# A change to a kernel

A Trainium2 kernel in Tile. Each change is traced through the code before it is run; then its result is given, and at the end why.

## The inputs

From the reference program:

~~~python
D_MODEL = 1024
BATCH = 1
SEQ = 256
DEPTH = 2
N_MIXERS = 4
Q_BLOCK = 128
GATHER_CHUNK = 16
MAX_POS_OFFSET = 4096
MLA_HEADS = 8
MLA_NOPE = 128
MLA_ROPE = 64
MLA_V = 128
MLA_Q_RANK = 256
MLA_KV_RANK = 256
ROPE_BASE = 10000.0
MOBA_HEADS = 8
MOBA_HD = 128
MOBA_BLOCK = 256
MOBA_TOPK = 3
NSA_HEADS = 8
NSA_GROUPS = 2
NSA_HD = 128
NSA_CMP_LEN = 32
NSA_CMP_STRIDE = 16
NSA_SEL_BLOCK = 64
NSA_SEL_TOPN = 16
NSA_WINDOW = 512
NSA_FORCE_BONUS = 100.0
SB_HEADS = 8
SB_HD = 128
D_FF = 2816
CONV_W = 3
LN_EPS = 1e-5
RMS_EPS = 1e-6
NEG = -1e30
TINY = 1e-30
DEEPNORM_ALPHA = (2 * DEPTH) ** 0.25
DEEPNORM_BETA = (8 * DEPTH) ** -0.25
kernel_name = 'hybrid_mla_moba_nsa_stickbreaking_trunk'
~~~

The reference program's inputs, by name, type and shape:

~~~text
x: float32 [1, 256, 1024]
c: float32 [1, 1024]
positions: int32 [1, 256]
mod_w: float32 [2, 1024, 6144]
mod_b: float32 [2, 6144]
ln_g: float32 [2, 2, 1024]
ln_b: float32 [2, 2, 1024]
ffn_w_in: float32 [2, 1024, 5632]
ffn_conv_w: float32 [2, 3, 2816]
ffn_conv_b: float32 [2, 2816]
ffn_w_out: float32 [2, 2816, 1024]
mla_w_in: float32 [1, 1024, 576]
mla_q_norm: float32 [1, 256]
mla_w_uq: float32 [1, 256, 1536]
mla_kv_norm: float32 [1, 256]
mla_w_ukv: float32 [1, 256, 2048]
mla_w_o: float32 [1, 1024, 1024]
moba_w_in: float32 [1, 1024, 3072]
moba_w_o: float32 [1, 1024, 1024]
nsa_w_in: float32 [0, 1024, 2584]
nsa_cmp_pos: float32 [0, 2, 32, 128]
nsa_cmp_w1: float32 [0, 2, 4096, 128]
nsa_cmp_w2: float32 [0, 2, 128, 128]
nsa_w_o: float32 [0, 1024, 1024]
sb_w_in: float32 [0, 1024, 3072]
sb_w_o: float32 [0, 1024, 1024]
~~~

## The kernel

This version passes the check below. Parts that the changes do not touch are left out, as marked.

~~~python
import math
from collections import deque
from contextlib import ExitStack
import concourse.bass as bass
import concourse.tile as tile
from concourse import mybir
from concourse.masks import make_identity
from concourse._compat import with_exitstack
F32 = mybir.dt.float32
F32R = mybir.dt.float32r
BF16 = mybir.dt.bfloat16
I32 = mybir.dt.int32
AF = mybir.ActivationFunctionType
ALU = mybir.AluOpType
PSUM = bass.MemoryType.PSUM
P = 128
D = 1024
S = 256
NJ = D // P
H = 8
DFF = 2816
NF = DFF // P
ALPHA = math.sqrt(2.0)
LN_EPS = 1e-5
RMS_EPS = 1e-6
ROPE_BASE = 10000.0
MASKED = -1e30
FAR = 1e38
MLA_SCALE = 192.0 ** -0.5
MOBA_SCALE = 128.0 ** -0.5
SLOPES = [2.0 ** -(h + 1) for h in range(H)]
INV_2PI = 1.0 / (2.0 * math.pi)
MAGIC = 12582912.0
# ... lines 34 to 36 left out
PI_SAFE = 3.1415925
OFF_MODB = 0
OFF_LNG = 96
OFF_LNB = 128
OFF_CW = 160
OFF_CB = OFF_CW + 2 * 3 * NF
OFF_QN = OFF_CB + 2 * NF
OFF_KN = OFF_QN + 2
NPAR = OFF_KN + 2
class InOrder:
    def __init__(self, tc, engine):
        self.tc, self.engine, self.last = tc, engine, None
    def __getattr__(self, name):
        f = getattr(self.engine, name)
        def call(*args, **kw):
            b = f(*args, **kw)
            if self.last is not None:
                self.tc.add_manual_dep(
                    b.ins, self.last.name,
                    mybir.DependencyInfo(mybir.DependencyClass.NoSync, mybir.DependencyReason.DATA),
                    reason="issue order")
            self.last = b.ins
            return b
        return call
@with_exitstack
def trunk_kernel(ctx: ExitStack, tc: tile.TileContext, xT, c_col, pos_row, pos_col, par, cst, mod,
                 w_mla_in, w_uqn, w_uqr, w_uk, w_uv, w_mla_o, w_qk, w_v, w_moba_o, w_f1, w_f2, out):
    nc = tc.nc
    V, A, T, Q = (InOrder(tc, e) for e in (nc.vector, nc.scalar, nc.tensor, nc.sync))
    G = nc.gpsimd
    RAWS = 4
    PIECES = 7
    HALF = 1024
    FINE = 512
    one = ctx.enter_context(tc.tile_pool(name="one", bufs=1))
    raws = ctx.enter_context(tc.tile_pool(name="raws", bufs=RAWS))
    wts = ctx.enter_context(tc.tile_pool(name="wts", bufs=PIECES))
    act = ctx.enter_context(tc.tile_pool(name="act", bufs=2))
    tmp = ctx.enter_context(tc.tile_pool(name="tmp", bufs=2))
    psy = ctx.enter_context(tc.tile_pool(name="psy", bufs=5, space=PSUM))
    psm = ctx.enter_context(tc.tile_pool(name="psm", bufs=3, space=PSUM))
    def table(func, ready):
        d = tmp.tile([P, 1], F32, name="tab", tag="tab")
        A.activation(d[0:1], ready[0:1, 0:1], func)
    modc2 = one.tile([P, 2, 6, 2, NJ], F32, name="modc2")
    modc = one.tile([P, 2, 6, NJ], F32, name="modc")
    cb = one.tile([P, NJ, P], F32, name="cb")
    cbf = cb.rearrange("p j n -> p (j n)")
    units = []
    for li in range(2):
        for a, b in ((1, 0), (2, 2), (4, 3), (5, 5)):
            if a == b:
                units += [(li, a, 2 * k, a, 2 * k + 1) for k in range(4)]
            else:
                units += [(li, a, j, b, j) for j in range(NJ)]
    def mod_quarter(u, raw, n):
        li, p0, j0, p1, j1 = units[u]
        k, b = n // 2, n % 2
        pp, jj = ((p0, j0), (p1, j1))[k]
        junk = tmp.tile([P, 512], BF16, name="junk", tag="junk")
        hs = slice(b * 512, (b + 1) * 512)
        V.scalar_tensor_tensor(junk, raw[:, k * D + b * 512:k * D + (b + 1) * 512], 1.0, cbf[:, hs],
                               op0=ALU.mult, op1=ALU.mult, accum_out=modc2[:, li, pp, b, jj:jj + 1])
        if n < 3:
            return
        if (li, p0) == (0, 1):
            for pp in (p0, p1):
                V.tensor_add(modc[:, li, pp, j0:j0 + 1], modc2[:, li, pp, 0, j0:j0 + 1],
                             modc2[:, li, pp, 1, j0:j0 + 1])
        elif j1 == NJ - 1:
            for pp in sorted({p0, p1}):
                V.tensor_add(modc[:, li, pp], modc2[:, li, pp, 0], modc2[:, li, pp, 1])
    class Load:
        def __init__(self, src, unit=None):
            self.src, self.unit, self.raw, self.wh, self.wl = src, unit, None, [None, None], [None, None]
    loads = []
    issued = [0]
    vq, aq = deque(), deque()
    def plan_weight(src):
        ld = Load(src)
        loads.append(ld)
        i = len(loads) - 1
        for p in range(2):
            aq.append((i, p))
            for b in range(HALF // FINE):
                vq.append((i, p, b))
        return ld
    next_unit = [0]
    def plan_mod(n=1):
        for _ in range(n):
            u = next_unit[0]
            next_unit[0] += 1
            loads.append(Load(mod[u], u))
            for k in range(4):
                vq.append((len(loads) - 1, 0, k))
    def issue(upto):
        while issued[0] < len(loads) and issued[0] <= upto:
            ld = loads[issued[0]]
            ld.raw = raws.tile([P, 2 * HALF], F32, name="raw", tag="raw")
            Q.dma_start(ld.raw, ld.src)
            issued[0] += 1
    AHEAD = 2
    def ahead():
        done = set(aq)
        return len({x[:2] for x in vq if loads[x[0]].unit is None and x[:2] not in done})
    def split_hi(n=1):
        for _ in range(n):
            if not aq or ahead() >= AHEAD:
                return
            i, p = aq.popleft()
            issue(i + RAWS - 1)
            ld = loads[i]
            ld.wh[p] = wts.tile([P, HALF], F32R, name="wh", tag="wh")
            ld.wl[p] = wts.tile([P, HALF], F32R, name="wl", tag="wl")
            A.copy(ld.wh[p], ld.raw[:, p * HALF:(p + 1) * HALF])
    def fill(n=1):
        for _ in range(n):
            if not vq:
                return
            i, p, b = vq.popleft()
            ld = loads[i]
            if ld.unit is not None:
                issue(i + RAWS - 1)
                mod_quarter(ld.unit, ld.raw, b)
                continue
            if aq and aq[0] == (i, p):
                split_hi()
            if b == 0:
                split_hi()
            o = b * FINE
            V.tensor_sub(ld.wl[p][:, o:o + FINE], ld.raw[:, p * HALF + o:p * HALF + o + FINE],
                         ld.wh[p][:, o:o + FINE].bitcast(F32))
    def todo(ld, p=1):
        i = loads.index(ld)
        last = 3 if ld.unit is not None else HALF // FINE - 1
        return sum(1 for x in vq if x <= (i, 0 if ld.unit is not None else p, last))
    def need(ld, p=1):
        fill(todo(ld, p))
    def mm3(ps, wh, wl, xh, xl, start, stop):
        T.matmul(ps, wh, xh, start=start, stop=False)
        T.matmul(ps, wl, xh, start=False, stop=False)
        T.matmul(ps, wh, xl, start=False, stop=stop)
    cc = one.tile([P, NJ], F32, name="cc")
    Q.dma_start(cc, c_col)
    plan_mod(1)
    issue(0)
    par_sb = one.tile([P, NPAR], F32, name="par_sb")
    Q.dma_start(par_sb, par)
    def modb(li, pp, j0=0, j1=NJ):
        o = OFF_MODB + (li * 6 + pp) * NJ
        return par_sb[:, o + j0:o + j1]
    def lng(li, k):
        o = OFF_LNG + (li * 2 + k) * NJ
        return par_sb[:, o:o + NJ]
    def lnb(li, k):
        o = OFF_LNB + (li * 2 + k) * NJ
        return par_sb[:, o:o + NJ]
    r = one.tile([P, NJ, S], F32, name="r")
    z = one.tile([P, NJ, S], F32, name="z")
# ... lines 196 to 198 left out
    def load_in(k):
        iraw[k] = raws.tile([P, 2, 576], F32, name="iraw", tag="raw")
        Q.dma_start(iraw[k], w_mla_in[k])
    load_in(0)
    posi = tmp.tile([P, S], I32, name="posi", tag="t")
    posci = one.tile([P, 2], I32, name="posci")
    cst_sb = one.tile([P, 2], F32, name="cst_sb")
    ident = one.tile([P, P], F32, name="ident")
    make_identity(nc, ident)
    eps_ln = one.tile([P, 1], F32, name="eps_ln")
    G.memset(eps_ln, LN_EPS)
    eps_rms = one.tile([P, 1], F32, name="eps_rms")
    G.memset(eps_rms, RMS_EPS)
    meanw = one.tile([P, P], F32, name="meanw")
    G.memset(meanw, 1.0 / D)
    meanr = one.tile([P, P], F32, name="meanr")
    G.memset(meanr, 1.0 / 256)
    swap = one.tile([P, P], F32, name="swap")
# ... lines 217 to 220 left out
    mask = one.tile([P, 384], F32, name="mask")
# ... lines 222 to 225 left out
    ce = one.tile([P, NJ], F32, name="ce")
    A.activation(ce, cc, AF.Exp, scale=-1.0)
    V.tensor_scalar(ce, ce, 1.0, None, op0=ALU.add)
    V.reciprocal(ce, ce)
    V.tensor_mul(ce, ce, cc)
    for hf in range(2):
        ps = psm.tile([P, 4, P], F32, name="cps", tag="mm")
# ... lines 233 to 235 left out
    hin = act.tile([P, NJ, S], F32, name="hin", tag="hh")
    cqp = psy.tile([P, 2, S], F32, name="cqp", tag="y")
    ckp = psy.tile([P, 2, S], F32, name="ckp", tag="y")
    krp = psy.tile([P, S], F32, name="krp", tag="y")
    gb0 = one.tile([P, 2, NJ], F32, name="gb0")
    mb1 = one.tile([P, NJ], F32, name="mb1")
    sin_t = one.tile([P, S], F32, name="sin_t")
    cos_t = one.tile([P, S], F32, name="cos_t")
    posb = one.tile([P, S], F32, name="posb")
    posc = one.tile([P, 2], F32, name="posc")
    def rotary():
        ang = tmp.tile([P, S], F32, name="ang", tag="g")
        V.tensor_copy(posb, posi)
        V.tensor_copy(posc, posci)
        V.tensor_scalar(ang, posb, cst_sb[:, 0:1], None, op0=ALU.mult)
        for dst, turn, quarter in ((sin_t, 0.0, 0.0), (cos_t, 0.25, math.pi / 2)):
            n = tmp.tile([P, S], F32, name="n", tag="t")
            V.tensor_scalar(n, ang, INV_2PI, turn, op0=ALU.mult, op1=ALU.add)
            V.tensor_scalar(n, n, MAGIC, None, op0=ALU.add)
            V.tensor_scalar(n, n, MAGIC, None, op0=ALU.subtract)
            V.scalar_tensor_tensor(dst, n, -PI2_A, ang, op0=ALU.mult, op1=ALU.add)
            V.scalar_tensor_tensor(dst, n, -PI2_B, dst, op0=ALU.mult, op1=ALU.add)
            V.scalar_tensor_tensor(dst, n, -PI2_C, dst, op0=ALU.mult, op1=ALU.add)
            if quarter:
                V.tensor_scalar(dst, dst, quarter, None, op0=ALU.add)
            V.tensor_scalar(dst, dst, PI_SAFE, -PI_SAFE, op0=ALU.min, op1=ALU.max)
            A.activation(dst, dst, AF.Sin)
        V.tensor_scalar(sin_t, sin_t, cst_sb[:, 1:2], None, op0=ALU.mult)
        table(AF.Abs_reciprocal_sqrt, sin_t)
    wuqr = act.tile([P, 2, 512], F32, name="wuqr", tag="k", bufs=1)
    wuqn = act.tile([P, 2, D], F32, name="wuqn", tag="v", bufs=1)
    lat = act.tile([P, 4, S], F32, name="lat", tag="hl")
    wuk = act.tile([P, 2, D], F32, name="wuk", tag="hh")
    wuv = act.tile([P, 2, D], F32, name="wuv", tag="hl")
    for j in range(NJ):
        if j + 1 < NJ:
            plan_mod(1)
            issue(j + 1)
        if j == 0:
            Q.dma_start(posi, pos_row.to_broadcast([P, S]))
            Q.dma_start(cst_sb, cst)
            Q.dma_start(posci, pos_col)
        if j == 1:
            Q.dma_start(z[:, 4:8], xT[:, 4:8])
        if j % 2 == 0 and j < NJ - 2:
            load_in(j // 2 + 1)
        if j == NJ - 2:
            Q.dma_start(wuqr, w_uqr)
            Q.dma_start(wuqn, w_uqn)
        k = j % 2
        raw = iraw[j // 2]
        if k == 0:
            krw = tmp.tile([P, 2, 2, 64], F32, name="krw", tag="krw", bufs=1)
            G.tensor_copy(krw, raw[:, :, 512:576].unsqueeze(2).to_broadcast([P, 2, 2, 64]))
        fill(4)
        if j == 0:
            V.tensor_scalar(mb1, modb(0, 1), 1.0, None, op0=ALU.add)
        V.tensor_add(gb0[:, 0, j:j + 1], modc[:, 0, 1, j:j + 1], mb1[:, j:j + 1])
        V.tensor_add(gb0[:, 1, j:j + 1], modc[:, 0, 0, j:j + 1], modb(0, 0, j, j + 1))
        A.activation(hin[:, j], z[:, j], AF.Identity, scale=gb0[:, 0, j:j + 1], bias=gb0[:, 1, j:j + 1])
        A.mul(r[:, j], z[:, j], ALPHA)
        for i in range(5):
            ps = cqp[:, i] if i < 2 else (ckp[:, i - 2] if i < 4 else krp)
            w = raw[:, k, i * P:(i + 1) * P] if i < 4 else krw[:, k].rearrange("p a b -> p (a b)")
            T.matmul(ps, w, hin[:, j], start=(j == 0 and i in (0, 2, 4)), stop=(j == NJ - 1 and i in (1, 3, 4)))
        if j == 2:
            rotary()
    def rsqrt(dst, v, eps, then=None, between=None):
        n = dst.shape[1]
        tg = "y" if n > 2 else "ys"
        y = tmp.tile([P, n], F32, name="y", tag=tg)
        y2 = tmp.tile([P, n], F32, name="y2", tag=tg)
        A.activation(y, v, AF.Abs_reciprocal_sqrt, bias=eps, scale=1.0)
        if then is not None:
            table(then, y)
        if between is not None:
            between()
        V.tensor_mul(y2, y, y)
        V.scalar_tensor_tensor(y2, v, eps, y2, op0=ALU.add, op1=ALU.mult)
        V.tensor_scalar(y2, y2, -0.5, 1.5, op0=ALU.mult, op1=ALU.add)
        V.tensor_mul(dst, y, y2)
    CUTS = ((0, P), (P, 384))
    class Head:
        def __init__(self, h, qk, v, oh, ol):
            self.h, self.qk, self.v, self.oh, self.ol = h, qk, v, oh, ol
        def scores(self):
            self.ps = ps = psy.tile([P, 384], F32, name="sps", tag="y")
            for i, (q, k) in enumerate(self.qk):
                T.matmul(ps[:, 0:P], q[:, 0:P], k[:, 0:P], start=(i == 0), stop=False)
                T.matmul(ps[:, P:384], q[:, P:S], k, start=False, stop=(i == len(self.qk) - 1))
        def softmax(self, bias, scale=None):
            ps = self.ps
            self.p = s = zf[:, (self.h % 5) * 384:(self.h % 5 + 1) * 384]
            st = tmp.tile([P, 8], F32, name="st", tag="st", bufs=4)
            for i, (a, b) in enumerate(CUTS):
                V.tensor_tensor_reduce(s[:, a:b], ps[:, a:b], bias[:, a:b],
                                       1.0 if scale is None else scale[:, i:i + 1], -3e38,
                                       op0=ALU.add, op1=ALU.max, accum_out=st[:, i:i + 1])
            V.tensor_scalar(st[:, 2:4], st[:, 0:2], -1.0, None, op0=ALU.mult)
            for i, (a, b) in enumerate(CUTS):
                A.activation(s[:, a:b], s[:, a:b], AF.Exp, bias=st[:, 2 + i:3 + i], scale=1.0,
                             accum_out=st[:, 4 + i:5 + i])
            self.st = st
        def normalise(self):
            st, s = self.st, self.p
            V.reciprocal(st[:, 6:8], st[:, 4:6])
            for i, (a, b) in enumerate(CUTS):
                V.tensor_scalar(s[:, a:b], s[:, a:b], st[:, 6 + i:7 + i], None, op0=ALU.mult)
        def turn(self):
            tp = psy.tile([P, 384], F32, name="tps", tag="y")
            for i in range(3):
                T.transpose(tp[:, i * P:(i + 1) * P], self.p[:, i * P:(i + 1) * P], ident)
            self.pT = tmp.tile([P, 384], F32, name="pT", tag="pT", bufs=2)
            A.copy(self.pT, tp)
        def weigh(self):
            v, pT, h = self.v, self.pT, self.h
            self.po = po = psy.tile([P, S], F32, name="po", tag="y")
            T.matmul(po, v[:, 0], pT[:, 0:S], start=True, stop=False)
            T.matmul(po[:, P:S], v[:, 1], pT[:, S:384], start=False, stop=True)
            A.copy(self.oh[:, h], po)
        def rest(self):
            V.tensor_sub(self.ol[:, self.h], self.po, self.oh[:, self.h].bitcast(F32))
    class Norm:
        def __init__(self, li, k):
            self.li, self.k = li, k
        def begin(self):
            self.gate = one.tile([P, NJ], F32, name="gate", tag="gate", bufs=2)
            pp = 2 if self.k == 0 else 5
            V.tensor_add(self.gate, modc[:, self.li, pp], modb(self.li, pp))
            self.acc = tmp.tile([P, 2, S], F32, name="acc", tag="acc", bufs=1)
        def chunks(self, js, pss, between=None):
            acc, sqs = self.acc, {}
            for j, ps in zip(js, pss):
                V.scalar_tensor_tensor(z[:, j], ps, self.gate[:, j:j + 1], r[:, j], op0=ALU.mult, op1=ALU.add)
                if j:
                    sqs[j] = tmp.tile([P, S], F32, name="sq", tag="sq")
                A.activation(sqs[j] if j else acc[:, 1], z[:, j], AF.Square)
            if between is not None:
                between()
            for j in js:
                if 0 < j < NJ - 1:
                    V.tensor_add(acc[:, 0], z[:, 0] if j == 1 else acc[:, 0], z[:, j])
            for j in js:
                if 0 < j < NJ - 1:
                    V.tensor_add(acc[:, 1], acc[:, 1], sqs[j])
                if j == NJ - 2:
                    self.st = psm.tile([P, 2, S], F32, name="stp", tag="mm")
                if j == NJ - 1:
                    T.matmul(self.st[:, 0], meanw, acc[:, 0], start=True, stop=False)
                    T.matmul(self.st[:, 1], meanw, acc[:, 1], start=False, stop=False)
                    T.matmul(self.st[:, 0], meanw, z[:, j], start=False, stop=False)
                    T.matmul(self.st[:, 1], meanw, sqs[j], start=False, stop=True)
        def columns(self):
            li, k = self.li, self.k
            s_, t_, l2 = (4, 3, li) if k == 0 else (1, 0, li + 1)
            self.cols = cols = one.tile([P, 4, NJ], F32, name="cols", tag="cols", bufs=2)
            V.tensor_add(cols[:, 0], modc[:, l2, s_], modb(l2, s_))
            V.tensor_scalar(cols[:, 0], cols[:, 0], 1.0, None, op0=ALU.add)
            V.tensor_mul(cols[:, 1], cols[:, 0], lnb(li, k))
            V.tensor_add(cols[:, 1], cols[:, 1], modc[:, l2, t_])
            V.tensor_add(cols[:, 1], cols[:, 1], modb(l2, t_))
            V.tensor_mul(cols[:, 0], cols[:, 0], lng(li, k))
            V.tensor_scalar(cols[:, 2], lng(li, k), ALPHA, None, op0=ALU.mult)
            V.tensor_scalar(cols[:, 3], lnb(li, k), ALPHA, None, op0=ALU.mult)
        def centre(self, js):
            for j in js:
                V.tensor_sub(z[:, j], z[:, j], self.st[:, 0])
        def scale(self, then):
            m2 = tmp.tile([P, S], F32, name="m2", tag="m2", bufs=1)
            self.rstd = tmp.tile([P, S], F32, name="rstd", tag="rstd", bufs=1)
            A.activation(m2, self.st[:, 0], AF.Square)
            self.centre((0, 1))
            V.scalar_tensor_tensor(m2, m2, -1.0, self.st[:, 1], op0=ALU.mult, op1=ALU.add)
            rsqrt(self.rstd, m2, eps_ln, then, lambda: self.centre((2,)))
        def next_input(self):
            cols = self.cols
            nh = act.tile([P, NJ, S], F32R, name="nh", tag="hh")
            nl = act.tile([P, NJ, S], F32R, name="nl", tag="hl")
# ... lines 414 to 416 left out
            for j in range(NJ):
                V.tensor_mul(z[:, j], z[:, j], self.rstd)
                A.activation(nh[:, j], z[:, j], AF.Identity, bias=cols[:, 1, j:j + 1], scale=cols[:, 0, j:j + 1])
                t = tmp.tile([P, S], F32, name="t", tag="t")
# ... lines 421 to 426 left out
        def residual(self, j):
            A.activation(r[:, j], z[:, j], AF.Identity, bias=self.cols[:, 3, j:j + 1], scale=self.cols[:, 2, j:j + 1])
# ... lines 429 to 444 left out
    class OutProj:
        def __init__(self, tiles, oh, ol, norm):
            self.tiles, self.oh, self.ol, self.norm, self.ps = tiles, oh, ol, norm, {}
        def piece(self, i, p):
            ld = self.tiles[i]
            need(ld, p)
            if i not in self.ps:
                if i < 3:
                    ps = psy.tile([P, 2, S], F32, name="wops", tag="y")
                    self.ps[i] = [ps[:, 0], ps[:, 1]]
                else:
                    self.ps[i] = [psy.tile([P, S], F32, name="wops", tag="y") for _ in range(2)]
            wh = ld.wh[p].rearrange("p (h n) -> p h n", h=4)
            wl = ld.wl[p].rearrange("p (h n) -> p h n", h=4)
            for c in range(2):
                cs = slice(c * P, (c + 1) * P)
                for h in range(4):
                    mm3(self.ps[i][c], wh[:, h, cs], wl[:, h, cs], self.oh[:, 4 * p + h], self.ol[:, 4 * p + h],
                        start=(p == 0 and h == 0 and (c == 0 or i == 3)),
                        stop=(p == 1 and h == 3 and (c == 1 or i == 3)))
        def sums(self, i, between=None):
            if i < 3:
                self.norm.chunks((2 * i, 2 * i + 1), self.ps[i], between)
            else:
                self.norm.chunks((6,), self.ps[i][:1])
                self.norm.chunks((7,), self.ps[i][1:])
    class Ffn:
        LAG = 3
        TAIL = 4
        def __init__(self, li, mods):
            self.li = li
            self.w1, self.w2 = {}, {}
            for f in range(NF):
                self.w1[f] = plan_weight(w_f1[li, f])
                if f >= self.LAG and (f - self.LAG) % 2 == 0:
                    self.w2[(f - self.LAG) // 2] = plan_weight(w_f2[li, (f - self.LAG) // 2])
                plan_mod(mods.get(f, 0))
            self.w2[NF // 2 - 1] = plan_weight(w_f2[li, NF // 2 - 1])
        def target(self, f):
            g = f - self.LAG
            if g >= 0 and g % 2 == 0:
                return self.w2[g // 2], 0
            if g >= 0 and f % 2 == 0 and f - 1 >= self.LAG and False:
                return self.w2[g // 2], 1
            return self.w1[f], 1
        def inproj(self, fs, arrive=None, step=None):
            ps = [psm.tile([P, 2, S], F32, name="abps", tag="mm") for _ in fs]
# ... lines 492 to 504 left out
        def outproj(self, f, ds):
            ld = self.w2[f // 2]
            need(ld, f % 2)
            wh, wl = ld.wh[f % 2], ld.wl[f % 2]
            for d in ds:
                mm3(self.y(d), wh[:, d * P:(d + 1) * P], wl[:, d * P:(d + 1) * P],
                    self.gh[:, f % 8], self.gl[:, f % 8], start=(f == 0 and (d % 2 == 0 or d == 7)),
                    stop=(f == NF - 1 and (d % 2 == 1 or d == 6)))
        def y(self, d):
            return self.yb[d // 2][:, d % 2] if d < 6 else self.yb[d - 3]
        def post(self, f, ps, n):
# ... lines 516 to 519 left out
            t1 = tmp.tile([P, S], F32, name="t1", tag="t")
# ... lines 521 to 532 left out
            g = tmp.tile([P, S], F32, name="g", tag="g")
# ... lines 534 to 540 left out
        def run(self, before, norm):
            LAG, TAIL = self.LAG, self.TAIL
            arrive = before.next_input()
            ps = None
            self.hh = self.hl = None
            def first():
                for j in arrive:
                    self.hh, self.hl = before.out
                    yield j
            self.yb = None
            ps = self.inproj((0, 1), first())
            self.yb = [psy.tile([P, 2, S], F32, name="ffy", tag="y") for _ in range(3)]
            self.yb += [psy.tile([P, S], F32, name="ffy", tag="y") for _ in range(2)]
            self.gh = act.tile([P, NJ, S], F32R, name="gh", tag="hh")
            self.gl = act.tile([P, NJ, S], F32R, name="gl", tag="hl")
# ... lines 556 to 559 left out
            for f in range(2, NF):
                ps = self.inproj((f,))[0]
                n = todo(*self.target(f + 1)) if f + 1 < NF else todo(self.w2[NF // 2 - 1], 1)
                n = self.post(*waiting, n) if waiting is not None else n
                for j in range(max(0, 2 * (f - 3)), min(NJ, 2 * (f - 2))):
                    before.residual(j)
                fill(n)
                waiting = f, ps
                if f >= LAG and f - LAG < NF - TAIL:
                    self.outproj(f - LAG, range(8))
            self.post(*waiting, 0)
            done = NF - TAIL
            norm.begin()
            for d in range(4):
                for ff in range(done, NF - 1):
                    self.outproj(ff, [d])
            for d in (0, 2):
# ... lines 577 to 589 left out
    Q.dma_start(wuk, w_uk)
    plan_mod(1)
    issue(9)
    Q.dma_start(wuv, w_uv)
    plan_mod(2)
    for i in range(4):
        wo_loads.append(plan_weight(w_mla_o[i]))
        plan_mod(2)
    ffn0 = Ffn(0, {f: 1 for f in range(4, 20)})
    for i in range(2):
        A.activation(lat[:, i], cqp[:, i], AF.Identity, scale=par_sb[:, OFF_QN + i:OFF_QN + i + 1])
    rkp = psm.tile([P, S], F32, name="rkp", tag="mm")
    def low_rank(w, base, b0):
        ps = psm.tile([P, 2, S], F32, name="lrp", tag="mm")
        for b in range(2):
            for k in range(2):
                o = (b0 + b) * P
                T.matmul(ps[:, b], w[:, k, o:o + P], lat[:, base + k], start=(b == 0 and k == 0),
                         stop=(b == 1 and k == 1))
        return ps
    def rope_mul(src):
        n = src.shape[1]
        m = tmp.tile([P, 2, 2, S], F32, name="rm", tag="rm", bufs=1)
        V.tensor_mul(m[:, 0, 0:n], src, cos_t.unsqueeze(1).to_broadcast([P, n, S]))
        V.tensor_mul(m[:, 1, 0:n], src, sin_t.unsqueeze(1).to_broadcast([P, n, S]))
        return m
    def rope_add(dst, m):
        n = dst.shape[1]
        ps = psm.tile([P, n, S], F32, name="swp", tag="mm")
        T.matmul(ps, ident, m[:, 0, 0:n], start=True, stop=False)
        T.matmul(ps, swap, m[:, 1, 0:n], start=False, stop=True)
        A.copy(dst, ps)
    q = act.tile([P, H, S], F32, name="q", tag="q", bufs=1)
    qr = act.tile([P, 4, S], F32, name="qr", tag="qr", bufs=1)
    kr = one.tile([P, 1, S], F32, name="kr")
    rk = tmp.tile([P, S], F32, name="rk", tag="rstd", bufs=1)
    rq = one.tile([P, 2], F32, name="rq")
    sqk = [tmp.tile([P, S], F32, name="sq", tag="sq") for _ in range(2)]
    for i in range(2):
        A.activation(sqk[i], ckp[:, i], AF.Square)
    mk = rope_mul(krp.unsqueeze(1))
    psr = low_rank(wuqr, 0, 0)
    for i in range(2):
        T.matmul(rkp, meanr, sqk[i], start=(i == 0), stop=(i == 1))
    rope_add(kr, mk)
    rsqrt(rk, rkp, eps_rms)
    for i in range(2):
        V.scalar_tensor_tensor(lat[:, 2 + i], ckp[:, i], par_sb[:, OFF_KN + i:OFF_KN + i + 1], rk,
                               op0=ALU.mult, op1=ALU.mult)
    m0 = rope_mul(psr)
    psr = low_rank(wuqr, 0, 2)
    sqq = [tmp.tile([P, S], F32, name="sq", tag="sq") for _ in range(2)]
    for i in range(2):
        A.activation(sqq[i], cqp[:, i], AF.Square)
    rope_add(qr[:, 0:2], m0)
    m1 = rope_mul(psr)
    rqp = psm.tile([P, 2], F32, name="rqp", tag="mm")
    for i in range(2):
        for t_ in range(2):
            T.matmul(rqp[:, t_:t_ + 1], sqq[i][:, t_ * P:(t_ + 1) * P], meanr[:, 0:1], start=(i == 0 and t_ == 0),
                     stop=(i == 1 and t_ == 1))
    for h in range(0, H, 2):
        A.copy(q[:, h:h + 2], low_rank(wuqn, 0, h))
        if h == 0:
            rsqrt(rq, rqp, eps_rms, AF.Exp)
            V.tensor_scalar(rq, rq, MLA_SCALE, None, op0=ALU.mult)
            rope_add(qr[:, 2:4], m1)
        fill(3)
    kk = act.tile([P, H, S], F32, name="kk", tag="k", bufs=1)
    for h in range(0, H, 2):
        A.copy(kk[:, h:h + 2], low_rank(wuk, 2, h))
        fill(3)
    v = act.tile([P, 2, D], F32, name="v", tag="v", bufs=1)
    oh = act.tile([P, NJ, S], F32R, name="oh", tag="hh")
    ol = act.tile([P, NJ, S], F32R, name="ol", tag="hl")
    heads = []
    for h in range(H):
        po = (h % 2) * 64
        heads.append(Head(h, [(q[:, h], kk[:, h]), (qr[po:po + 64, h // 2], kr[po:po + 64, 0])],
                          v[:, :, h * P:(h + 1) * P], oh, ol))
    heads[0].scores()
# ... lines 671 to 673 left out
    for hf in range(2):
        for t_ in range(2):
            ps = psm.tile([P, 512], F32, name="vps", tag="mm")
            for k in range(2):
                T.matmul(ps, lat[:, 2 + k, t_ * P:(t_ + 1) * P], wuv[:, k, hf * 512:(hf + 1) * 512],
                         start=(k == 0), stop=(k == 1))
            A.copy(v[:, t_, hf * 512:(hf + 1) * 512], ps)
            if t_ == 0 and hf == 0:
                heads[0].normalise()
                heads[1].normalise()
            fill(2)
    norm = Norm(0, 0)
    proj = OutProj(wo_loads, oh, ol, norm)
    for h in range(2, H + 3):
        if h < H:
            heads[h].scores()
            heads[h].softmax(mask, rq)
        if h < H + 2:
            heads[h - 2].turn()
        if h >= 3:
            heads[h - 3].weigh()
        if h < H:
            fill(1)
            heads[h].normalise()
        elif h < H + 2:
            proj.piece(h - H, 0)
        if h >= 3:
            heads[h - 3].rest()
        fill(1)
    table(AF.Abs_reciprocal_sqrt, heads[7].pT)
    norm.begin()
    for i in range(4):
        if i >= 2:
            proj.piece(i, 0)
        proj.piece(i, 1)
        proj.sums(i, (lambda: fill(3)) if i < 3 else None)
        if i < 3:
            fill(3)
    norm.columns()
    before, norm = norm, Norm(0, 1)
    need(ffn0.w1[1], 0)
    qk_loads, v_loads = [], []
    ffn0.run(before, norm)
    for hp in range(4):
        v_loads.append(plan_weight(w_v[hp]))
        for i in range(2):
            qk_loads.append(plan_weight(w_qk[2 * hp + i]))
        plan_mod(2)
    wo_loads = [plan_weight(w_moba_o[i]) for i in range(4)]
    ffn1 = Ffn(1, {f: 1 for f in range(4, 8)})
    norm.columns()
    dist = one.tile([P, 384], F32, name="dist")
# ... lines 726 to 731 left out
    before, norm = norm, Norm(1, 0)
    arrive = before.next_input()
    q = act.tile([P, H, S], F32, name="q", tag="q", bufs=1)
    kk = act.tile([P, H, S], F32, name="kk", tag="k", bufs=1)
    v = act.tile([P, 2, D], F32, name="v", tag="v", bufs=1)
    hh = hl = None
    def vmm(ps, ld, j):
        need(ld, j // 4)
        wh, wl = ld.wh[j // 4], ld.wl[j // 4]
        o = (j % 4) * S
        for t_ in range(2):
            ts = slice(t_ * P, (t_ + 1) * P)
            T.matmul(ps[:, t_], hh[:, j, ts], wh[:, o:o + S], start=(j == 0 and t_ == 0), stop=False)
            T.matmul(ps[:, t_], hh[:, j, ts], wl[:, o:o + S], start=False, stop=False)
            T.matmul(ps[:, t_], hl[:, j, ts], wh[:, o:o + S], start=False, stop=(j == NJ - 1 and t_ == 1))
    def qmm(ps, ld, j):
        need(ld, j // 4)
        wh, wl = ld.wh[j // 4], ld.wl[j // 4]
        for c in range(2):
            o = (j % 4) * S + c * P
            mm3(ps[:, c], wh[:, o:o + P], wl[:, o:o + P], hh[:, j], hl[:, j],
                start=(j == 0 and c == 0), stop=(j == NJ - 1 and c == 1))
    def v_out(hp, ps):
        A.copy(v[:, :, hp * S:(hp + 1) * S], ps)
    def qk_out(h, ps):
        A.mul(q[:, h], ps[:, 0], MOBA_SCALE)
        A.copy(kk[:, h], ps[:, 1])
    biases = {}
    def make_bias(h):
        biases[h] = tmp.tile([P, 384], F32, name="bias", tag="bias")
        A.mul(biases[h], dist, -SLOPES[h])
    ps3 = [psm.tile([P, 2, S], F32, name="pps", tag="mm") for _ in range(2)]
    ps3.append(psy.tile([P, 2, S], F32, name="pps", tag="y"))
# ... lines 765 to 770 left out
    for _ in arrive:
        pass
    oh = act.tile([P, NJ, S], F32R, name="oh", tag="hh")
    ol = act.tile([P, NJ, S], F32R, name="ol", tag="hl")
# ... lines 775 to 779 left out
    proj = OutProj(wo_loads, oh, ol, norm)
    def project(mm, ld, fills):
        ps = psm.tile([P, 2, S], F32, name="pps", tag="mm")
        for j in range(NJ):
            mm(ps, ld, j)
        fill(fills)
        return ps
    for j in range(NJ):
        before.residual(j)
    for hp in range(1, 4):
        a, b = heads[2 * hp - 2], heads[2 * hp - 1]
        a.scores()
        fill(3)
        make_bias(2 * hp - 1)
        ps = project(vmm, v_loads[hp], 0)
        a.softmax(biases[2 * hp - 2])
        fill(3)
        a.normalise()
        fill(2)
# ... lines 799 to 802 left out
        ps = project(qmm, qk_loads[2 * hp], 0)
        b.softmax(biases[2 * hp - 1])
        fill(3)
        b.normalise()
        fill(4)
# ... lines 808 to 810 left out
        ps = project(qmm, qk_loads[2 * hp + 1], 0)
        a.rest()
        fill(6)
# ... lines 814 to 819 left out
    a.softmax(biases[6])
    proj.piece(0, 0)
    a.normalise()
    b.scores()
# ... lines 824 to 829 left out
    a.rest()
    table(AF.Abs_reciprocal_sqrt, b.pT)
    proj.piece(2, 0)
    b.weigh()
    b.rest()
    norm.begin()
    for i in range(4):
        if i >= 3:
            proj.piece(i, 0)
        proj.piece(i, 1)
        proj.sums(i, (lambda: fill(2)) if i < 3 else None)
        if i < 3:
            fill(2)
    norm.columns()
    before, norm = norm, Norm(1, 1)
    need(ffn1.w1[1], 0)
    ffn1.run(before, norm)
    norm.output()
def kernel(**inputs):
# ... lines 849 to 852 left out
    def cols(v):
        return np.moveaxis(v.reshape(v.shape[:-1] + (v.shape[-1] // P, P)), -1, 0).reshape(P, -1)
    def ktile(w, n):
        k, m = w.shape
        return w.reshape(k // P, P, m // n, n).transpose(2, 1, 0, 3)
# ... lines 858 to 860 left out
    mods = []
    for li in range(2):
# ... lines 863 to 870 left out
    def kmaj(w):
        w = w.reshape(2, P, -1)
        return w.transpose(1, 0, 2).reshape(P, -1)
# ... lines 874 to 877 left out
    cst = np.stack([np.tile(freq, 4), np.tile(np.repeat(np.array([1.0, -1.0], np.float32), 32), 2)], axis=1)
# ... lines 879 to 903 left out
    for k, v in feeds.items():
        arrays[f"in_{k}_dram"] = v
        args[k] = nc.dram_tensor(f"in_{k}_dram", v.shape, mybir.dt.from_np(v.dtype), kind="ExternalInput").ap()
    args["out"] = nc.dram_tensor("out_0_dram", (P, NJ, S), F32, kind="ExternalOutput").ap()
# ... lines 908 to 913 left out
~~~

## The check

Each version is built for the chip and then run in the instruction-level simulator with its race detector on. The run must end, and the outputs must be finite and agree with the reference within bounds. A version can fail by a data race, a semaphore race, a deadlock, NaN or inf, wrong values, a read of memory that it has not written, or a refusal by the build. The simulator fills memory that was never written with NaN and refuses most reads of bytes that still belong to an earlier tile. Tile gives a tile its slot at its first write; tiles of one tag take their slots in the order in which the code first writes them, while other ready work may be reordered; a deadlock over slots is found when the kernel is built.

## Change 1, to the kernel above

~~~diff
--- before.py
+++ after.py
@@ -67,7 +67,6 @@
     RAWS = 4
     PIECES = 7
     HALF = 1024
-    FINE = 512
     one = ctx.enter_context(tc.tile_pool(name="one", bufs=1))
     raws = ctx.enter_context(tc.tile_pool(name="raws", bufs=RAWS))
     wts = ctx.enter_context(tc.tile_pool(name="wts", bufs=PIECES))
@@ -78,7 +77,6 @@
     def table(func, ready):
         d = tmp.tile([P, 1], F32, name="tab", tag="tab")
         A.activation(d[0:1], ready[0:1, 0:1], func)
-    modc2 = one.tile([P, 2, 6, 2, NJ], F32, name="modc2")
     modc = one.tile([P, 2, 6, NJ], F32, name="modc")
     cb = one.tile([P, NJ, P], F32, name="cb")
     cbf = cb.rearrange("p j n -> p (j n)")
@@ -89,37 +87,24 @@
                 units += [(li, a, 2 * k, a, 2 * k + 1) for k in range(4)]
             else:
                 units += [(li, a, j, b, j) for j in range(NJ)]
-    def mod_quarter(u, raw, n):
+    def mod_half(u, raw, n):
         li, p0, j0, p1, j1 = units[u]
-        k, b = n // 2, n % 2
-        pp, jj = ((p0, j0), (p1, j1))[k]
-        junk = tmp.tile([P, 512], BF16, name="junk", tag="junk")
-        hs = slice(b * 512, (b + 1) * 512)
-        V.scalar_tensor_tensor(junk, raw[:, k * D + b * 512:k * D + (b + 1) * 512], 1.0, cbf[:, hs],
-                               op0=ALU.mult, op1=ALU.mult, accum_out=modc2[:, li, pp, b, jj:jj + 1])
-        if n < 3:
-            return
-        if (li, p0) == (0, 1):
-            for pp in (p0, p1):
-                V.tensor_add(modc[:, li, pp, j0:j0 + 1], modc2[:, li, pp, 0, j0:j0 + 1],
-                             modc2[:, li, pp, 1, j0:j0 + 1])
-        elif j1 == NJ - 1:
-            for pp in sorted({p0, p1}):
-                V.tensor_add(modc[:, li, pp], modc2[:, li, pp, 0], modc2[:, li, pp, 1])
+        pp, jj = ((p0, j0), (p1, j1))[n]
+        junk = tmp.tile([P, D], BF16, name="junk", tag="junk", bufs=1)
+        V.scalar_tensor_tensor(junk, raw[:, n * D:(n + 1) * D], 1.0, cbf, op0=ALU.mult, op1=ALU.mult,
+                               accum_out=modc[:, li, pp, jj:jj + 1])
     class Load:
         def __init__(self, src, unit=None):
             self.src, self.unit, self.raw, self.wh, self.wl = src, unit, None, [None, None], [None, None]
     loads = []
     issued = [0]
-    vq, aq = deque(), deque()
+    vq, aq, mq = deque(), deque(), deque()
     def plan_weight(src):
         ld = Load(src)
         loads.append(ld)
-        i = len(loads) - 1
         for p in range(2):
-            aq.append((i, p))
-            for b in range(HALF // FINE):
-                vq.append((i, p, b))
+            aq.append((len(loads) - 1, p))
+            vq.append((len(loads) - 1, p))
         return ld
     next_unit = [0]
     def plan_mod(n=1):
@@ -127,24 +112,24 @@
             u = next_unit[0]
             next_unit[0] += 1
             loads.append(Load(mod[u], u))
-            for k in range(4):
-                vq.append((len(loads) - 1, 0, k))
+            for k in range(2):
+                mq.append((len(loads) - 1, k))
     def issue(upto):
         while issued[0] < len(loads) and issued[0] <= upto:
             ld = loads[issued[0]]
             ld.raw = raws.tile([P, 2 * HALF], F32, name="raw", tag="raw")
             Q.dma_start(ld.raw, ld.src)
             issued[0] += 1
+    def issue_ahead():
+        first = min([x[0][0] for x in (vq, mq) if x], default=len(loads))
+        issue(first + RAWS - 1)
     AHEAD = 2
-    def ahead():
-        done = set(aq)
-        return len({x[:2] for x in vq if loads[x[0]].unit is None and x[:2] not in done})
     def split_hi(n=1):
         for _ in range(n):
-            if not aq or ahead() >= AHEAD:
+            if not aq or len(vq) - len(aq) >= AHEAD:
                 return
             i, p = aq.popleft()
-            issue(i + RAWS - 1)
+            issue(i)
             ld = loads[i]
             ld.wh[p] = wts.tile([P, HALF], F32R, name="wh", tag="wh")
             ld.wl[p] = wts.tile([P, HALF], F32R, name="wl", tag="wl")
@@ -153,23 +138,24 @@
         for _ in range(n):
             if not vq:
                 return
-            i, p, b = vq.popleft()
-            ld = loads[i]
-            if ld.unit is not None:
-                issue(i + RAWS - 1)
-                mod_quarter(ld.unit, ld.raw, b)
-                continue
+            i, p = vq[0]
             if aq and aq[0] == (i, p):
                 split_hi()
-            if b == 0:
-                split_hi()
-            o = b * FINE
-            V.tensor_sub(ld.wl[p][:, o:o + FINE], ld.raw[:, p * HALF + o:p * HALF + o + FINE],
-                         ld.wh[p][:, o:o + FINE].bitcast(F32))
+            vq.popleft()
+            split_hi()
+            ld = loads[i]
+            V.tensor_sub(ld.wl[p], ld.raw[:, p * HALF:(p + 1) * HALF], ld.wh[p].bitcast(F32))
+            issue_ahead()
+    def mods(n=1):
+        for _ in range(n):
+            if not mq:
+                return
+            i, k = mq.popleft()
+            issue(i)
+            mod_half(loads[i].unit, loads[i].raw, k)
+            issue_ahead()
     def todo(ld, p=1):
-        i = loads.index(ld)
-        last = 3 if ld.unit is not None else HALF // FINE - 1
-        return sum(1 for x in vq if x <= (i, 0 if ld.unit is not None else p, last))
+        return sum(1 for x in vq if x <= (loads.index(ld), p))
     def need(ld, p=1):
         fill(todo(ld, p))
     def mm3(ps, wh, wl, xh, xl, start, stop):
@@ -287,7 +273,7 @@
         if k == 0:
             krw = tmp.tile([P, 2, 2, 64], F32, name="krw", tag="krw", bufs=1)
             G.tensor_copy(krw, raw[:, :, 512:576].unsqueeze(2).to_broadcast([P, 2, 2, 64]))
-        fill(4)
+        mods(2)
         if j == 0:
             V.tensor_scalar(mb1, modb(0, 1), 1.0, None, op0=ALU.add)
         V.tensor_add(gb0[:, 0, j:j + 1], modc[:, 0, 1, j:j + 1], mb1[:, j:j + 1])
@@ -471,14 +457,14 @@
     class Ffn:
         LAG = 3
         TAIL = 4
-        def __init__(self, li, mods):
+        def __init__(self, li, units):
             self.li = li
             self.w1, self.w2 = {}, {}
             for f in range(NF):
                 self.w1[f] = plan_weight(w_f1[li, f])
                 if f >= self.LAG and (f - self.LAG) % 2 == 0:
                     self.w2[(f - self.LAG) // 2] = plan_weight(w_f2[li, (f - self.LAG) // 2])
-                plan_mod(mods.get(f, 0))
+                plan_mod(units.get(f, 0))
             self.w2[NF // 2 - 1] = plan_weight(w_f2[li, NF // 2 - 1])
         def target(self, f):
             g = f - self.LAG
@@ -564,6 +550,7 @@
                 for j in range(max(0, 2 * (f - 3)), min(NJ, 2 * (f - 2))):
                     before.residual(j)
                 fill(n)
+                mods(2 if f >= 4 else 0)
                 waiting = f, ps
                 if f >= LAG and f - LAG < NF - TAIL:
                     self.outproj(f - LAG, range(8))
@@ -654,11 +641,11 @@
             rsqrt(rq, rqp, eps_rms, AF.Exp)
             V.tensor_scalar(rq, rq, MLA_SCALE, None, op0=ALU.mult)
             rope_add(qr[:, 2:4], m1)
-        fill(3)
+        mods(1)
     kk = act.tile([P, H, S], F32, name="kk", tag="k", bufs=1)
     for h in range(0, H, 2):
         A.copy(kk[:, h:h + 2], low_rank(wuk, 2, h))
-        fill(3)
+        mods(1)
     v = act.tile([P, 2, D], F32, name="v", tag="v", bufs=1)
     oh = act.tile([P, NJ, S], F32R, name="oh", tag="hh")
     ol = act.tile([P, NJ, S], F32R, name="ol", tag="hl")
@@ -681,7 +668,8 @@
             if t_ == 0 and hf == 0:
                 heads[0].normalise()
                 heads[1].normalise()
-            fill(2)
+            mods(1)
+            fill(1)
     norm = Norm(0, 0)
     proj = OutProj(wo_loads, oh, ol, norm)
     for h in range(2, H + 3):
@@ -693,22 +681,20 @@
         if h >= 3:
             heads[h - 3].weigh()
         if h < H:
-            fill(1)
+            mods(1)
             heads[h].normalise()
         elif h < H + 2:
             proj.piece(h - H, 0)
         if h >= 3:
             heads[h - 3].rest()
-        fill(1)
     table(AF.Abs_reciprocal_sqrt, heads[7].pT)
     norm.begin()
     for i in range(4):
         if i >= 2:
             proj.piece(i, 0)
         proj.piece(i, 1)
-        proj.sums(i, (lambda: fill(3)) if i < 3 else None)
-        if i < 3:
-            fill(3)
+        proj.sums(i, (lambda: mods(2)) if i < 3 else None)
+        mods(1 if i < 3 else 0)
     norm.columns()
     before, norm = norm, Norm(0, 1)
     need(ffn0.w1[1], 0)
@@ -789,28 +775,28 @@
     for hp in range(1, 4):
         a, b = heads[2 * hp - 2], heads[2 * hp - 1]
         a.scores()
-        fill(3)
         make_bias(2 * hp - 1)
         ps = project(vmm, v_loads[hp], 0)
         a.softmax(biases[2 * hp - 2])
-        fill(3)
+        fill(2)
         a.normalise()
-        fill(2)
+        mods(1)
         v_out(hp, ps)
         b.scores()
         a.turn()
         make_bias(2 * hp)
         ps = project(qmm, qk_loads[2 * hp], 0)
         b.softmax(biases[2 * hp - 1])
-        fill(3)
+        fill(2)
         b.normalise()
-        fill(4)
+        mods(2)
         qk_out(2 * hp, ps)
         a.weigh()
         b.turn()
         ps = project(qmm, qk_loads[2 * hp + 1], 0)
         a.rest()
-        fill(6)
+        fill(2)
+        mods(2)
         b.weigh()
         qk_out(2 * hp + 1, ps)
         b.rest()
@@ -837,9 +823,7 @@
         if i >= 3:
             proj.piece(i, 0)
         proj.piece(i, 1)
-        proj.sums(i, (lambda: fill(2)) if i < 3 else None)
-        if i < 3:
-            fill(2)
+        proj.sums(i, (lambda: (fill(2), mods(1))) if i < 3 else None)
     norm.columns()
     before, norm = norm, Norm(1, 1)
     need(ffn1.w1[1], 0)
~~~

### Trace

1. The diff, hunk by hunk.
   - `FINE` and `modc2` (one pool, 768 bytes per partition) are removed.
   - `mod_quarter` becomes `mod_half`: `junk` is [P, 1024] BF16 with one buffer, and `accum_out` goes straight into `modc`.
   - A third queue `mq` holds two halves per modulation unit. `vq` holds one entry per weight half.
   - `issue_ahead` is new, `split_hi` calls `issue(i)`, `fill` subtracts 1024 columns, and `mods` is new. All touch tag "raw" (4 slots), and `split_hi` and `fill` also "wh"/"wl" (7 each).
   - `todo` is simplified, and the `Ffn` parameter is renamed `units`.
   - Call sites: `fill(4)` becomes `mods(2)` in the input loop. `Ffn.run` gains `mods(2 if f >= 4 else 0)`. The q, kk, v, head, sums and MoBA loops get new mixtures of `mods` and `fill`.

2. Operands and space. `junk` takes 1024 x 2 = 2048 bytes once, where it took 1024 bytes twice, so the space is the same, and `modc2` gives back 768. `cbf` is [P, 1024] F32 and `raw[:, n*D:(n+1)*D]` has the same shape. The whole-half subtraction has two 1024-column SBUF operands. Shapes and memories fit.

3. Is every `modc` column written before it is read in the input loop? Loads 0..7 are units 0..7, pairing parts 1 and 0 at column j. Trip j=0 runs halves (0,0) and (0,1), which write `modc[:,0,1,0]` and `modc[:,0,0,0]`. Trip 7 does the same for column 7. The `gb0` additions follow on the same engine, and Tile adds the waits. This closes.

4. Load numbers after the loop. `units` has 2 x (8+4+8+4) = 48 entries. Printed plans give 8 + 1 + 2 + 8 + 16 + 8 + 4 = 47, and `issue(9)` suggests one more `plan_mod(1)` among the left-out lines. More than one is excluded, because `units[u]` and the passing code allow only 48. Taking that extra one:
   - loads 8..11 are M (modulation);
   - 12 W, 13-14 M, 15 W, 16-17 M, 18 W, 19-20 M, 21 W, 22-23 M;
   - Ffn0: 24, 25, 26 W (f=0..2), 27 and 28 W (f=3 and its w2), 29 W (f=4), 30 M.

   Exactly 12 units, or 24 halves, lie between the input loop and load 30. Without the extra one there are 22.

5. Does `norm.begin` for layer 0 see part 2, and `norm.columns` parts 4 and 3? The q loop gives 4 halves, kk 4, v 4, and heads h=2..7 give 6, so 18 come before `norm.begin`. Part 2 is units 8..11, which need 8. The sums loop gives `mods(2)` and `mods(1)` for i=0,1,2, so 9 more and 27 in all. Parts 4 and 3 end at half 24. Both reads follow their writes.

6. The same count raises a question: 27 halves are asked for and only 24 precede Ffn0's weights. What do halves 25 to 27 touch? The weight side has to be followed first.

7. Weight queue in the v loop, one `fill(1)` per trip.
   - Trip 1: `mods` takes (13,0). `fill` splits (12,0), then (12,1), and subtracts (12,0).
   - Trip 2: `mods` takes (13,1). `fill` splits (15,0) and subtracts (12,1). `issue_ahead` has first=14 and issues up to 17.
   - Trip 3: subtracts (15,0). Trip 4: subtracts (15,1), splits (18,0) and issues up to 19.

   Afterwards `vq[0]=(18,0)` and the front of `mq` is 16. The left-out lines after `heads[0].scores()` are not touched by the diff; they could not hold a `mods` call, and three lines are far from the many fills needed to alter what follows.

8. Head loop. No `fill` remains except through `need`. Six halves consume loads 16, 17 and 19. `proj.piece(0,0)` and `proj.piece(1,0)` need loads 12 and 15, already subtracted, so `todo` is 0. Now `vq[0]=(18,0)`, `mq[0]=(20,0)`, and issuing has reached 21.

9. Sums, i=0: halves (20,0), (20,1), (22,0). The last calls `issue(22)` while 18 is unread by V. Is this a deadlock? Under strict rotation it would be, since 22 would take 18's slot. Slots come from a free pool, however, and 19 and 20 are finished. Live tiles are 18, 21 and 22, which fit in four. i=1: halves (22,1), (23,0), (23,1), with live 18, 21 and 23. This also fits.

10. Sums, i=2. `piece(2,0)` fills (18,0) and `piece(2,1)` fills (18,1). The latter splits (21,0), and `issue_ahead` issues up to 24. Live: 21, 24. Then `chunks` calls `mods(2)`. The queue's front is now (30,0), so `issue(30)` walks `while issued[0] < len(loads) and issued[0] <= upto` and traces DMAs for 25, 26, 27, 28, 29 and 30. With 21 and 24 live, 25 and 26 fill the four slots. Tile 27 needs a release.

11. Who can release? Tile 21 needs `V.tensor_sub` of (21,0) and (21,1), traced later, in `piece(3,0)` and `piece(3,1)`. Tiles 24, 25 and 26 need V subtractions traced later still. The next V instruction is `mod_half` on raw 30. `V` is an `InOrder` wrapper, so each V instruction is chained behind the preceding one, and the subtractions cannot be moved ahead. `Q` is chained as well, and tiles of one tag are first written in code order, so 30 cannot skip past 27. The cycle: V's `mod_half(30)` waits for DMA 30, which is behind DMA 27, which waits for the release of 21, which waits for V subtractions behind `mod_half(30)`. No guard in `mods` limits `i`; `issue_ahead`'s bound of first+3 does not apply to the plain `issue(i)`.

12. Does the assumed hidden unit matter? Without it only 22 halves precede Ffn0, so the jump to its first M load comes at the 23rd half, still earlier. Neither case escapes.

13. Remaining places. The wh/wl lead stays bounded by `len(vq) - len(aq) >= AHEAD`. A `modc` column accumulated directly has one writer. The later MoBA and Ffn counts lie beyond the cycle. Parts of `run` are left out and are not needed.

14. Weighing. No value or race fault is met before step 10. The cycle over the four raw slots follows from static counts and fixed V and Q order, so it holds on every schedule, and it should be found when the kernel is built. The forecast is a deadlock.

Verdict before the run: it deadlocks (chance of passing: 5 in 100).

### Result

The version deadlocked.

~~~text
DeadlockException: Deadlock detected!
Tile raw_944 (needed by I-945, InstDMACopy from kernel.py::52) is waiting for a slot of tag 'raw' (without tag= or offset=, a tile's tag is its name) of pool 'raws' (bufs=4); all of that tag's slots are held by raw_652, raw_908, raw_940, raw_942.
If the tiles on a line above must be live at the same time, raise bufs= for their tag or give some of them another tag.
  line 892, in kernel: with tile.TileContext(nc) as tc:
~~~

## Trying a fix

Step 10 found this fault: raw_944 fits load 27, and raw_652, raw_908, raw_940 and raw_942 fit 21, 24, 25 and 26. A repair can make `mods` decline a load that four slots cannot reach; the guard there also covers `mods(1)` in the second sums loop.

~~~diff
--- before.py
+++ after.py
@@ -150,4 +150,7 @@
         for _ in range(n):
             if not mq:
+                return
+            i = mq[0][0]
+            if len({x[0] for x in (*vq, *mq) if x[0] <= i}) > RAWS:
                 return
             i, k = mq.popleft()
~~~

Load 22 counts 18, 21, 22 and passes; load 30 counts eight and is declined, after all 24 halves that layer 0's columns read. `Ffn.run` takes one unit per trip from f=4, enough for its sixteen. The MoBA stage offers 18 halves for the 16 required. The new risk is a declined half that a reader needs, giving a read of memory that is not written. A second risk is the weight lead, which reaches seven "wh" tiles in the last sums loop, and unseen fills could exceed it. Chance of passing: 80 in 100.

The patched version passed the check.

The run confirms that the guard in `mods` cures the fault for the check; it was not run on a chip. It gives up the halves asked for early, three of them in the sums at i=2. "all 24 halves that layer 0's columns read" is wrong: the gate reads eight, the columns sixteen. The figure of seven "wh" tiles cannot be settled from the printed lines: it depends on fills and splits in left-out lines, and the pass shows only that the slots sufficed. The plain `issue(i)` in `split_hi` has no such guard.

## Why change 1 failed

The rule comes from the code: a raw tile needs a free slot among `bufs=4`, and DMAs take slots in load order. A half may therefore be taken only if at most `RAWS` loads up to its own are still unread. Before the change one `vq` in load order held both kinds, so V's reads of modulation loads could not run past its reads of weight loads.

On a chip. The build stops while the instructions are being ordered, so no program exists and nothing reaches a chip.

The trace in hindsight. The forecast was right. Steps 10 and 11 decided it, and they hold. Step 4 rests on an inferred hidden `plan_mod(1)`, and step 7 guesses that the three left-out lines hold no decisive fills; the deadlock is consistent with both and proves neither. The pass of the patched version bears out the reading that `mods` ran past the weights. The bound in step 13 limits only the weight halves split and not yet subtracted, not the "wh" and "wl" tiles still held for matmuls. Step 9 is borne out in part: the guard admits 22 and 23 by counting unread loads, and the patched version was built.

To carry over. When one load queue is split into two that share a buffer pool in load order, and one engine reads both in a fixed order, count how far each consumer has run at every call, and check that the loads not yet consumed, up to and including the one whose half that engine reads next, never outnumber the pool's buffers.
